# A change to a kernel

A Trainium2 kernel in raw Bass. Each change is traced through the code before it is run; then its result is given, and at the end why.

## The inputs

From the reference program:

~~~python
D_MODEL = 1024
BATCH = 1
SEQ = 512
DEPTH = 1
N_META = 16
CHUNK = 128
PAD = CHUNK - N_META
RET_HEADS = 4
RET_DK = D_MODEL // RET_HEADS
RET_DV = 2 * RET_DK
SB_HEADS = D_MODEL // 64
SB_DH = 64
D_FF = -(-8 * D_MODEL // (3 * 256)) * 256
ROPE_BASE = 10000.0
NORM_EPS = 1e-6
GN_EPS = 1e-5
PROJ_SPLIT = (
    RET_HEADS * RET_DK,
    RET_HEADS * RET_DK,
    RET_HEADS * RET_DV,
    RET_HEADS * RET_DV,
    SB_HEADS * SB_DH,
    SB_HEADS * SB_DH,
    SB_HEADS * SB_DH,
    D_MODEL,
    D_MODEL,
)
PROJ_WIDTH = sum(PROJ_SPLIT)
HEAD_DIM = 64
MIX_WIDTH = D_MODEL
W_A = MIX_WIDTH // 2
W_B = MIX_WIDTH - W_A
N_HEADS_A = W_A // HEAD_DIM
N_HEADS_B = W_B // HEAD_DIM
CONV_A_WIDTH = 3
CONV_B_WIDTH = 31
IN_PROJ_WIDTH = 3 * W_A + 2 * W_B
D_FF_2 = ((8 * D_MODEL // 3 + 255) // 256) * 256
RMS_EPS = 1e-6
LN_EPS = 1e-5
_drawn_inputs = setup_inputs
def setup_inputs(seed=0):
    out = dict(first_inputs(seed))
    for name, value in second_inputs(seed + 1).items():
        if name != "x":
            out[name + "_2"] = value
    return out
def setup_inputs(seed=0):
    import zlib
    import numpy as np
    out = dict(_drawn_inputs(seed))
    spreads = {}
    factors = {'norm_mix_post': 2.669,
     'norm_ffn_pre': 2.716,
     'norm_ffn_post': 12.965,
     'conv_b_bias_2': 43.416,
     'ln_b_gain_2': 155.24,
     'ln_b_bias_2': 200.0,
     'pre_mix_norm_2': 4.566,
     'post_mix_norm_2': 15.38,
     'pre_ffn_norm_2': 3.675,
     'post_ffn_norm_2': 17.784,
     'meta_tokens_2': 2.678}
    for name, (base, spread) in spreads.items():
        noise = np.random.default_rng([zlib.crc32(name.encode()), seed]).standard_normal(out[name].shape)
        drawn = base * np.exp(spread * noise) if base else spread * noise
        out[name] = __import__('jax').numpy.asarray(drawn.astype(out[name].dtype))
    for name, factor in factors.items():
        out[name] = (out[name] * factor).astype(out[name].dtype)
    return out
~~~

## The kernel

This version passes the check below. Parts that the changes do not touch are left out, as marked.

~~~python
from contextlib import ExitStack
import numpy as np
import concourse.bass as bass
from concourse import mybir
F32 = mybir.dt.float32
F32R = mybir.dt.float32r
ACT = mybir.ActivationFunctionType
ALU = mybir.AluOpType
P = 128
D = 1024
DT = D // P
SEQ = 512
META = 16
# ... lines 14 to 27 left out
BLOCKS = SEQ // P
KEY_OFF = [0, 512, 896, 1152]
KEY_LEN = [SEQ - P * b for b in range(BLOCKS)]
PACKED = sum(KEY_LEN)
KEY_BANK = [0, 1, 2, 2]
KEY_COL = [0, 0, 0, 256]
PARTS = [(0, 0, 512), (1, 512, 384), (2, 896, 384)]
# ... lines 35 to 90 left out
class Steps:
    def __init__(self, sem, names):
        self.sem, self.names, self.n = sem, list(names), 0
        self.index = {x: k for k, x in enumerate(self.names)}
        assert len(self.index) == len(self.names)
    def at(self, name, i=0):
        return self.index[name] + 1 + len(self.names) * i
    def step(self, name):
        want = self.names[self.n % len(self.names)]
        assert name == want, (name, want)
        self.n += 1
        return self.sem, 1
def build(nc, units, xfm, meta2, consts, dec, vecs, out):
# ... lines 104 to 106 left out
    def sem(name):
        return ctx.enter_context(nc.semaphore(name))
# ... lines 109 to 118 left out
    psum = ctx.enter_context(nc.psum_tensor("psum", [P, 8, 512], F32))
# ... lines 120 to 134 left out
    V_hi = sb("V_hi", [P, 2 * BLOCKS, 3, SB_DH], F32R, quad)
    V_lo = sb("V_lo", [P, 2 * BLOCKS, 3, SB_DH], F32R, quad)
    sp = sb("sp", [P, PACKED], F32, quad)
    sp_hi = sb("sp_hi", [P, PACKED], F32R, quad)
    sp_lo = sb("sp_lo", [P, PACKED], F32R, quad)
    sp_all_hi = sb("sp_all_hi", [P, SEQ], F32R, quad)
    sp_all_lo = sb("sp_all_lo", [P, SEQ], F32R, quad)
    a_f = sb("a_f", [P, PACKED], F32, quad)
    a_hi = sb("a_hi", [P, PACKED], F32R, quad)
    a_lo = sb("a_lo", [P, PACKED], F32R, quad)
# ... lines 145 to 170 left out
    S_f = sb("S_f", [P, PACKED], F32, head)
    S_hi = sb("S_hi", [P, PACKED], F32R, head)
    S_lo = sb("S_lo", [P, PACKED], F32R, head)
# ... lines 174 to 210 left out
    w_hi_ready = sem("w_hi_ready")
    w_lo_ready = sem("w_lo_ready")
    strip_done = sem("strip_done")
    strip_free = sem("strip_free")
    x_in = [sem(f"x_in{n}") for n in range(4)]
    vec_in = sem("vec_in")
    ones_ready = sem("ones_ready")
    x_loaded = sem("x_loaded")
    decay_loaded = sem("decay_loaded")
    memset_done = sem("memset_done")
    keys_padded = sem("keys_padded")
    stored = sem("stored")
    sq_done = sem("sq_done")
    sq_added = sem("sq_added")
    std_ready = sem("std_ready")
    norm_scaled = sem("norm_scaled")
    x_hi_ready = sem("x_hi_ready")
    x_lo_ready = sem("x_lo_ready")
    post_done = sem("post_done")
    km_ready = sem("km_ready")
    qk_act = Steps(sem("qk_act"), ["K_hi0", "K_hi1", "Q_hi"])
    mk_act = Steps(sem("mk_act"), ["m_abs", "m_exp", "m_ln", "m_hi", "am_exp", "am_hi"])
    mk_dve = Steps(sem("mk_dve"), ["m_sp", "m_lo", "am_lo"])
    mk_pe = Steps(sem("mk_pe"), ["m_scores", "m_rows", "y_meta"])
    y_out = sem("y_out")
    y_hi_ready = sem("y_hi_ready")
    y_lo_ready = sem("y_lo_ready")
# ... lines 238 to 246 stand in the diff
    r_act = Steps(sem("r_act"), ["V_hi0", "VM_hi0", "V_hi1", "V_hi2", "VM_hi1", "V_hi3",
                                 "S_hi", "SM_hi", "g_sig0", "g_sig1", "g_sig2", "g_sig3",
                                 "y_sq0", "y_sq1", "y_sq2", "y_sq3", "ln", "std",
                                 "z_hi0", "z_hi1", "z_hi2", "z_hi3"])
    r_dve = Steps(sem("r_dve"), ["V_lo0", "V_lo2", "S0", "S1", "S2", "S3", "SM", "S_lo", "SM_lo",
                                 "y0", "y1", "y2", "y3", "ys1", "ys2", "ys3",
                                 "yc0", "yc1", "yc2", "yc3", "sqs1", "sqs2", "sqs3", "yg",
                                 "z0", "z1", "z_lo0", "z2", "z_lo1", "z3", "z_lo2", "z_lo3"])
    r_pe = Steps(sem("r_pe"), ["scores", "y", "mean", "var"])
    premixed = sem("premixed")
    mixed = sem("mixed")
    quad_ready = sem("quad_ready")
    gate_used = sem("gate_used")
    m_split_hi = sem("m_split_hi")
    m_split_lo = sem("m_split_lo")
    f_act = Steps(sem("f_act"), ["sig0", "sig1", "M_hi"])
    f_dve = Steps(sem("f_dve"), ["act0", "act1", "prod", "M_lo"])
    eps_ready = sem("eps_ready")
    eps_added = sem("eps_added")
    acc_zero = sem("acc_zero")
    ret_zero = sem("ret_zero")
    c_act = Steps(sem("c_act"), ["y_hi0", "y_hi1", "y_hi2", "y_hi3", "zsq0", "zsq1", "zsq2", "zsq3", "ln", "std",
                                 "sig0", "lin0", "sig1", "lin1", "zhi0", "sig2", "lin2", "zhi1",
                                 "sig3", "lin3", "zhi2", "zhi3"])
    short = [f"ca{c}_{k}" for k in range(TAPS_A) for c in range(2)]
    c_dve = Steps(sem("c_dve"), ["pad", "glu0", "glu1", "glu2", "glu3", "u0", "u1"] + short + ["ya0", "ya1", "u2", "u3"]
                  + ["2nd" + x for x in short] + ["ya2", "ya3"]
                  + [f"{x}{t}" for x in ("zc", "zn", "yb") for t in range(CT)])
    c_pe = Steps(sem("c_pe"), [f"{x}{t}" for x in ("mean", "var") for t in range(CT)])
    y2_ready = sem("y2_ready")
    conv_step = sem("conv_step")
    def place_of(u, ring):
        for phase in ("ffn0", "ffn0_2"):
            n = u - START[phase][0] if type(u) is int else -1
# ... lines 281 to 292 left out
    def as_f32(ap):
        return ap.bitcast(F32)
# ... lines 295 to 308 left out
    def _(sync):
# ... lines 310 to 321 left out
        def load(u, slot):
            sync.wait_ge(w_hi_ready, u - 1)
            sync.wait_ge(w_lo_ready, u - 1)
# ... lines 325 to 358 left out
    def _(pool):
        nc.gpsimd.memset(ones[:, :], 1.0).then_inc(ones_ready, 1)
        pool.wait_ge(x_lo_ready, DT)
        for r in range(2):
            other = slice(SB_DH * (1 - r), SB_DH * (2 - r))
            for n, x in enumerate((K_hi, K_lo)):
                if r or n:
                    pool.wait_ge(keys_padded, 2 * r + n)
                nc.gpsimd.memset(as_f32(x[other, :, r, :]), 0.0).then_inc(keys_padded, 1)
        for n, x in enumerate((VM_hi[MROWS:P, :, :], VM_lo[MROWS:P, :, :], m_hi[MROWS:P, :], m_lo[MROWS:P, :])):
            pool.wait_ge(keys_padded, 4 + n)
            nc.gpsimd.memset(as_f32(x), 0.0).then_inc(keys_padded, 1)
        pool.wait_ge(keys_padded, 8)
# ... lines 372 to 375 left out
        for x in (RVM_hi, RVM_lo, SM_hi, SM_lo):
            nc.gpsimd.memset(as_f32(x[:, :]), 0.0).then_inc(ret_zero, 1)
# ... lines 378 to 381 left out
    def _(pe):
# ... lines 383 to 388 left out
        def take(at, s, after_wide=None):
            if after_wide is not None and after_wide < 3:
                pe.wait_ge(strip_free, at.strip(s) - (1, 2, 2)[after_wide])
            elif not (type(at.strip(s)) is int and at.strip(s) < at.depth):
                pe.wait_ge(strip_free, at.strip(s) + 1 - at.depth)
        def unit(at, j, s, kind, width, x, cs=None, ready=None, after_wide=False):
            pe.wait_ge(w_lo_ready, at.unit(j) + 1)
            w = [ring3(r[at.ring(j)], kind) for r in (w_hi, w_lo)]
            tiles = {"P": 8, "R": 4, "D": 2}[kind]
            cs = range(STRIPS[kind]) if cs is None else cs
            groups = [cs[:2]] + [[c] for c in cs[2:]] if ready else [[c] for c in cs]
            halves = [(0, HALF), (HALF, FULL)] if width == FULL else [(META, FULL)]
            for group in groups:
                for c in group:
                    take(at, s + c, c if after_wide else None)
                for k in range(tiles):
                    if ready and group is groups[0]:
                        pe.wait_ge(*ready(k))
                    for c in group:
                        for n, (a, b) in enumerate(halves):
# ... lines 409 to 417 left out
        def sums(n, width, ks=range(DT)):
# ... lines 419 to 421 left out
            for k in ks:
                pe.wait_ge(sq_done, DT * n + k + 1)
                for hf, (a, b) in enumerate(halves):
# ... lines 425 to 435 left out
        def keep_warm(n, bank=5):
# ... lines 437 to 444 left out
        ALL = slice(None)
        def value_strip(at, j, s, half, meta):
            pe.wait_ge(w_lo_ready, at.unit(j) + 1)
            take(at, s)
            w = [ring3(r[at.ring(j)], "P") for r in (w_hi, w_lo)]
            parts = [(0, n * 256, split(X_hi, X_lo, ALL, ALL, slice(META + b * P, META + (b + 1) * P)))
                     for n, b in enumerate((2 * half, 2 * half + 1))]
            for nb, col, x in parts:
                for k in range(DT):
                    end = half == 1 and x is parts[-1][2] and k == DT - 1
                    mm3(psum[:, at.bank(s) + nb, col:col + 256], (x[0][:, k], x[1][:, k]),
                        (w[0][:, k, :], w[1][:, k, :]), k == 0 and col == 0, k == DT - 1,
                        (strip_done, 1) if end else None)
            if half == 0:
                rows = meta.stop - meta.start
                for k in range(DT):
                    for y in w:
                        m = nc.tensor.matmul(psum[0:rows, at.bank(s) + 1, 0:256], XM[:, k, meta], y[:, k, :],
                                             start=k == 0 and y is w[0], stop=k == DT - 1 and y is w[1],
                                             skip_group_check=True)
                m.then_inc(strip_done, 1)
        def key_strip(at, j, s, ready=None, first=False):
            pe.wait_ge(w_lo_ready, at.unit(j) + 1)
            take(at, s)
            w = [ring3(r[at.ring(j)], "P") for r in (w_hi, w_lo)]
            for k in range(DT):
                if ready:
                    pe.wait_ge(*ready(k))
                last = k == DT - 1
                for n, (a, b) in enumerate(((0, HALF), (HALF, FULL))):
                    mm3(psum[:, at.bank(s) + n, 0:HALF], [y[:, k, 0:P] for y in w], from_x(k, a, b),
                        k == 0, last, (strip_done, 1) if last and n else None)
                if first:
                    mm3(psum[:, at.bank(s + 1), :], [y[:, k, P:2 * P] for y in w], from_x(k, META, FULL),
                        k == 0, last, (strip_done, 1) if last else None)
# ... lines 480 to 486 stand in the diff
                    split(Q_hi, Q_lo, ALL, t, slice(b * P, SEQ)), b < 3, False)
                m = nc.tensor.matmul(psum[:, 4 + KEY_BANK[b], KEY_COL[b]:KEY_COL[b] + P],
                                     cmat[:, C_IDENT, :], cmat[:, C_BLOCKED, :], start=False, stop=False,
# ... lines 490 to 497 stand in the diff
                        m = nc.tensor.matmul(psum[:, 4 + KEY_BANK[b], c0:c0 + KEY_LEN[b2]],
# ... lines 499 to 505 stand in the diff
                mk_pe.step("m_scores"))
        def meta_logs(r, p, g):
            if r == 0:
                pe.wait_ge(mk_dve.sem, mk_dve.at("m_lo", p))
                for x in (m_hi, m_lo):
                    nc.tensor.matmul(psum[0:MROWS, 7, :], cmat[:, C_TRI_META, 0:MROWS], x[:, :], start=False,
                                     stop=False, skip_group_check=True)
            pe.wait_ge(hd_dve.sem, hd_dve.at("all_lo", g))
            for x in (sp_all_hi, sp_all_lo):
                m = nc.tensor.matmul(psum[0:MROWS, 7, :], cmat[:, C_ROWS + r, 0:MROWS], x[:, :], start=False,
                                     stop=False, skip_group_check=True)
# ... lines 517 to 530 stand in the diff
                mk_pe.step("y_meta"))
        def quad_body(at, i, has_d, has_next):
            g, p = 4 * i, 2 * i
            dj, ds = 2, 4
            nj, ns = (3, 12) if has_d else (2, 4)
            value_strip(at, 0, 0, 0, slice(0, MROWS))
            logs(g)
            value_strip(at, 0, 1, 1, None)
            meta_logs(0, p, g)
            scores(0, 1, at, 1, g + 1)
            pe.wait_ge(v_dve.sem, v_dve.at("VM_lo", i))
            pe.wait_ge(strip_free, at.strip(1) + 1)
            outputs(0, 0, g, p)
            key_strip(at, 1, 2)
            logs(g + 1)
            unit(at, 1, 2, "P", SEQ, from_x, [1])
            meta_logs(1, p, g + 1)
            outputs(0, 1, g + 1, p)
            scores(1, 0, at, 3, g + 2)
            meta_outputs(0, p)
            meta_scores(1, p + 1)
            y = seq_of(Y_hi, Y_lo)
            if has_d:
                pe.wait_ge(y_lo_ready, p)
                unit(at, dj, ds, "D", SEQ, y, range(4))
            else:
                keep_warm(24, 2)
            logs(g + 2)
            if has_d:
                unit(at, dj, ds, "D", SEQ, y, range(4, 8))
            meta_logs(0, p + 1, g + 2)
            scores(1, 1, at, 3, g + 3)
            outputs(1, 0, g + 2, p + 1)
            if has_next:
                key_strip(at, nj, ns)
            else:
                pe.wait_ge(strip_free, at.strip(11) + 1)
                keep_warm(20, 2)
            logs(g + 3)
            if has_next:
                unit(at, nj, ns, "P", SEQ, from_x, [1])
            meta_logs(1, p + 1, g + 3)
            outputs(1, 1, g + 3, p + 1)
            if has_next:
                scores(0, 0, at, ns + 1, g + 4)
            meta_outputs(1, p + 1)
            if has_next:
                meta_scores(0, p + 2)
        at = Place("quad_start")
# ... lines 580 to 588 stand in the diff
        quad_body(Place("quad_last"), QUADS - 1, True, False)
        pe.wait_ge(y_lo_ready, 2 * QUADS)
        unit(Place("quad_end"), 0, 0, "D", SEQ, seq_of(Y_hi, Y_lo))
        def gates(phase):
            def body(i):
                at = Place(phase, i, 2, 4)
                for j in range(2):
                    unit(at, j, 2 * j, "P", SEQ, from_x)
            loop(pe, 2, body)
        def ret_scores(i):
            pe.wait_ge(t_dve.sem, t_dve.at("k_meta", i))
            for b in range(BLOCKS):
                for t in range(2):
                    mm3(psum[:, 4 + KEY_BANK[b], KEY_COL[b]:KEY_COL[b] + KEY_LEN[b]],
                        split(RK_hi, RK_lo, ALL, t, slice(META + b * P, META + (b + 1) * P)),
                        split(RQ_hi, RQ_lo, ALL, t, slice(b * P, SEQ)), t == 0 and b < 3, t == 1)
            for t in range(2):
                mm3(psum[0:2 * META, 7, :],
                    split(RKM_hi, RKM_lo, ALL, t, ALL),
                    split(RQ_hi, RQ_lo, ALL, t, ALL), t == 0, t == 1,
                    r_pe.step("scores") if t else None)
        def mean():
            nc.tensor.matmul(psum[:, 4, :], ones[:, :], S_f[:, 0:SEQ], start=True, stop=True)\
                .then_inc(*r_pe.step("mean"))
# ... lines 613 to 615 left out
        def head_body(at, i, has_next):
            for n in range(2):
                for half in range(2):
                    value_strip(at, n, 2 * n + half, half, slice(META, 3 * META))
# ... lines 620 to 622 left out
            for e in range(4):
                for b in range(BLOCKS):
                    mm3(psum[:, 4 + e, b * P:SEQ],
                        split(VZ_hi, VZ_lo, ALL, b, slice(e * P, (e + 1) * P)),
                        split(S_hi, S_lo, ALL, slice(KEY_OFF[b], KEY_OFF[b] + KEY_LEN[b])),
                        b == 0, False)
                mm3(psum[:, 4 + e, :], split(RVM_hi, RVM_lo, ALL, slice(e * P, (e + 1) * P)),
# ... lines 630 to 649 left out
        at = Place("head0")
# ... lines 651 to 664 left out
        def ffn(tag, n):
            def up_first(at, ready):
                for j in range(2):
                    pe.wait_ge(w_lo_ready, at.unit(j) + 1)
# ... lines 669 to 700 left out
        at = Place("conv_b")
        for j in range(4):
            unit(at, j, 2 * j, "P", FULL, from_x, None, counted(x_lo_ready, 2 * DT) if j == 0 else None)
        at = Place("conv_a")
# ... lines 705 to 707 left out
        at = Place("w_out2_a")
# ... lines 709 to 720 left out
        at = Place("w_out2_b").four()
# ... lines 722 to 729 left out
    def _(act):
        def a(out_, in_, f, **kw):
            return nc.scalar.activation(out_, in_, f, **kw)
        def split_hi(at, j):
            act.wait_ge(w_loaded[at.ring(j)], 16 * (at.loads(j) + 1))
            a(place_of(at.unit(j) + 2, at.ring(j))[0], w_raw[at.ring(j)][:, :], ACT.Copy).then_inc(w_hi_ready, 1)
        def strips(at, s, n=1):
            act.wait_ge(strip_done, at.strip(s) + n)
        def norm(n, src, width, k_split=None, first=None):
# ... lines 739 to 761 left out
            a(dst, dst, ACT.Exp, scale=-0.5).then_inc(std_ready, 1)
            if n % 4 == 2:
                a(eps_v[:, :], ps, ACT.Identity, scale=NORM_EPS / P, bias=g_col("eps_v", 0)).then_inc(eps_ready, 1)
            if k_split is not None:
                for k in range(DT):
                    act.wait_ge(norm_scaled, scaled(n) + k + 1)
                    a(X_hi[:, k, 0:width] if width == FULL else X_hi[:, k, META:FULL],
                      normed[:, k % 2, 0:width], ACT.Copy).then_inc(x_hi_ready, 1)
# ... lines 770 to 776 left out
                if then:
                    then(k)
            return src
        def use(functions):
            act.preload_act_table_set({"ln, exp": "natural_log_exp_and_others",
                                       "sigmoid": "sigmoid_and_others"}[functions])
        norm(0, squares(0, lambda k: h[:, k, :], FULL, lambda k: act.wait_ge(x_in[k // 2], 16)), FULL, 0)
        act.wait_ge(consts_in, 16 * 2)
        a(cmat[:, :, :].rearrange("p a b -> p (a b)"), acc[:, 0:2, :].rearrange("p a b -> p (a b)")[:, 0:N_CMAT * P],
          ACT.Copy).then_inc(cmat_ready, 1)
        H1, H0 = slice(SEQ, PACKED), slice(0, SEQ)
        def softplus(g):
            act.wait_ge(hd_pe.sem, hd_pe.at("scores", g))
            for n in (1, 2, 0):
                bank, off, w = PARTS[n]
                a(sp[:, off:off + w], psum[:, 4 + bank, 0:w], ACT.Abs).then_inc(*hd_act.step(f"abs{n}"))
            for n, cols, ready in ((1, H1, "abs2"), (0, H0, "abs0")):
                act.wait_ge(hd_act.sem, hd_act.at(ready, g))
                a(sp[:, cols], sp[:, cols], ACT.Exp, scale=-1.0).then_inc(*hd_act.step(f"exp{n}"))
            for n, cols in ((1, H1), (0, H0)):
                act.wait_ge(hd_act.sem, hd_act.at(f"exp{n}", g))
                a(sp[:, cols], sp[:, cols], ACT.Ln, bias=g_col("one", 0)).then_inc(*hd_act.step(f"ln{n}"))
            for n, cols, ready in ((1, H1, "sp2"), (0, H0, "sp0")):
                act.wait_ge(hd_dve.sem, hd_dve.at(ready, g))
                a(sp_hi[:, cols], sp[:, cols], ACT.Copy).then_inc(*hd_act.step(f"hi{n}"))
# ... lines 802 to 812 stand in the diff
            act.wait_ge(mk_act.sem, mk_act.at("m_abs", p))
            a(m_f[0:MROWS, :], m_f[0:MROWS, :], ACT.Exp, scale=-1.0).then_inc(*mk_act.step("m_exp"))
            act.wait_ge(mk_act.sem, mk_act.at("m_exp", p))
            a(m_f[0:MROWS, :], m_f[0:MROWS, :], ACT.Ln, bias=g_col("one", 0)[0:MROWS]).then_inc(*mk_act.step("m_ln"))
            act.wait_ge(mk_dve.sem, mk_dve.at("m_sp", p))
            a(m_hi[0:MROWS, :], m_f[0:MROWS, :], ACT.Copy).then_inc(*mk_act.step("m_hi"))
        def meta_weights(p):
            act.wait_ge(mk_pe.sem, mk_pe.at("m_rows", p))
            a(m_f[0:MROWS, :], psum[0:MROWS, 7, :], ACT.Exp).then_inc(*mk_act.step("am_exp"))
            act.wait_ge(mk_act.sem, mk_act.at("am_exp", p))
            a(m_hi[0:MROWS, :], m_f[0:MROWS, :], ACT.Copy).then_inc(*mk_act.step("am_hi"))
        def key_hi(t, at, s, p):
            strips(at, s)
            for r in range(2):
                own = slice(SB_DH * r, SB_DH * (r + 1))
                a(wide(K_hi[own, t, r, :]), strip_view(at.bank(s), FULL)[own], ACT.Copy)\
                    .then_inc(*qk_act.step(f"K_hi{r}"))
        def query_hi(t, at, s):
            strips(at, s)
            a(Q_hi[:, t, :], psum[:, at.bank(s), :], ACT.Copy, scale=SB_DH ** -0.5).then_inc(*qk_act.step("Q_hi"))
        def value_hi(at, half):
            strips(at, half)
            a(V_hi[:, 4 * half:4 * half + 4, 0:3:2, :],
              psum[:, at.bank(half), :].rearrange("p (a r c) -> p a r c", r=2, c=SB_DH), ACT.Copy)\
                .then_inc(*v_act.step(f"V_hi{half}"))
            if half == 0:
                act.wait_ge(strip_free, at.strip(0) + 1)
                a(VM_hi[0:MROWS, :, :], VM[0:MROWS, :, :], ACT.Copy).then_inc(*v_act.step("VM_hi"))
        def y_hi(t, p):
            act.wait_ge(y_out, p + 1)
            a(Y_hi[:, t, :], Y[:, :], ACT.Copy).then_inc(y_hi_ready, 1)
# ... lines 844 to 860 left out
            split_hi(at, 1)
            meta_softplus(p + 1)
            weights(g + 2)
            if has_d:
                strips(at, 11)
                split_hi(at, 2)
            y_hi(0, p)
            softplus(g + 3)
            if has_next:
                key_hi(0, at, ns, p + 2)
            weights(g + 3)
            if has_next:
                query_hi(0, at, ns + 1)
            meta_weights(p + 1)
            if has_next:
                split_hi(at, nj)
        at = Place("quad_start")
        act.wait_ge(x_lo_ready, DT)
        a(XM[:, :, 0:2 * META].rearrange("p k (r m) -> p k r m", r=2),
          as_f32(X_lo[:, :, 0:META]).unsqueeze(2).broadcast_to([P, DT, 2, META]), ACT.Copy).then_inc(quad_ready, 1)
        a(XM[:, :, 2 * META:3 * META], as_f32(X_hi[:, :, 0:META]), ACT.Copy).then_inc(quad_ready, 1)
        act.wait_ge(ones_ready, 1)
        for x in (V_hi, V_lo):
            a(x[:, :, 1, :], ones[:, 0:SB_DH].unsqueeze(1).broadcast_to([P, 2 * BLOCKS, SB_DH]), ACT.Copy,
              scale=0.0).then_inc(quad_ready, 1)
        key_hi(0, at, 0, 0)
        query_hi(0, at, 1)
        split_hi(at, 0)
        quad_body(Place("quad_first"), 0, False, True)
        with act.Fori(1, QUADS - 1) as i:
            quad_body(Place("quads", i, 4, 14, first=1), i, True, True)
        quad_body(Place("quad_last"), QUADS - 1, True, False)
        y_hi(1, 2 * QUADS - 1)
        at = Place("quad_end")
        strips(at, 7)
        split_hi(at, 0)
        def gates(phase):
            use("sigmoid")
            act.wait_ge(strip_free, START[phase][1])
            def body(i):
                at = Place(phase, i, 2, 4)
                for j in range(2):
                    for c in range(2):
                        strips(at, 2 * j + c)
                        if i or j:
                            act.wait_ge(gate_used, 4 * i + 2 * j + c - 1)
                        a(sig[:, c, 0:SEQ], strip_view(at.bank(2 * j + c), SEQ), ACT.Sigmoid).then_inc(strip_free, 1)
                    split_hi(at, j)
            loop(act, 2, body, 2)
        def turned_hi(x, hi, width, i):
            for t in range(2):
                act.wait_ge(t_dve.sem, t_dve.at(f"{x}_r{t + 1}", i))
                a(hi[:, t, :], turned[:, t, 0:width], ACT.Copy).then_inc(*t_act.step(f"R{x.upper()}_hi{t}"))
        def gate_hi(at, m):
            strips(at, 8 + m)
            a(gate[:, m, 0:SEQ], strip_view(at.bank(8 + m), SEQ), ACT.Sigmoid).then_inc(strip_free, 1)
        def head_body(at, i, has_next):
            for n in range(2):
                for half in range(2):
                    s = 2 * n + half
                    strips(at, s)
                    a(VZ_hi[:, 2 * half:2 * half + 2, 256 * n:256 * (n + 1)],
                      psum[:, at.bank(s), :].rearrange("p (b c) -> p b c", b=2), ACT.Copy)\
                        .then_inc(*r_act.step(f"V_hi{s}"))
                    if half == 0:
                        a(RVM_hi[0:2 * META, 256 * n:256 * (n + 1)], psum[0:2 * META, at.bank(s) + 1, 0:256], ACT.Copy)\
# ... lines 927 to 929 left out
            a(S_hi[:, :], S_f[:, :], ACT.Copy).then_inc(*r_act.step("S_hi"))
            act.wait_ge(r_dve.sem, r_dve.at("SM", i))
            a(SM_hi[0:2 * META, :], SM_f, ACT.Copy).then_inc(*r_act.step("SM_hi"))
# ... lines 933 to 963 left out
            a(r_std[:, :], r_std[:, :], ACT.Exp, scale=-0.5).then_inc(*r_act.step("std"))
            for e in range(4):
                act.wait_ge(r_dve.sem, r_dve.at(f"z{e}", i))
                a(VZ_hi[:, e, :], RY[:, e, :], ACT.Copy).then_inc(*r_act.step(f"z_hi{e}"))
# ... lines 968 to 979 left out
        at = Place("head0")
# ... lines 981 to 988 left out
        at = Place("head_out")
        for k in range(DT):
            act.wait_ge(mixed, k + 1)
            a(X_hi[:, k, META:FULL], acc[:, k, :], ACT.Copy).then_inc(m_split_hi, 1)
# ... lines 993 to 1004 left out
        def pre_ffn(n, s, gain, at):
            def split_first(k):
                act.wait_ge(post_done, DT * (n // 2 - 1) + k + 1)
                a(X_hi[:, k, META:FULL], h[:, k, META:FULL], ACT.Copy, scale=g_col(gain, k)).then_inc(x_hi_ready, 1)
# ... lines 1009 to 1011 left out
        def ffn(tag, n):
# ... lines 1013 to 1021 left out
            def hidden(i, slot):
                a(M_hi[:, slot, :, :], silu_a[:, :, :], ACT.Copy).then_inc(*f_act.step("M_hi"))
# ... lines 1024 to 1049 left out
        at = Place("conv_b")
        def take(at, s, n, f, dst, free=None):
# ... lines 1052 to 1059 left out
        for half in range(2):
            take(at, 4 * half, FULL, ACT.Sigmoid, conv_sig, (c_dve.sem, c_dve.at("glu1")) if half else None)
            split_hi(at, 2 * half)
            take(at, 4 * half + 2, FULL, ACT.Copy, glu_val, (c_dve.sem, c_dve.at("glu1")) if half else None)
            split_hi(at, 2 * half + 1)
        at = Place("conv_a")
        for half in range(2):
            for j, (dst, n, free) in enumerate(((c_in, FULL, (y2_ready, 2)), (u_in, FULL, (y2_ready, 2)), (b_in, SEQ, (y2_ready, 2)))):
                take(at, 6 * half + 2 * j, n, ACT.Copy, dst, free if half else None)
                if j < 2:
                    split_hi(at, 3 * half + j)
            for t in (2 * half, 2 * half + 1):
                act.wait_ge(c_dve.sem, c_dve.at(f"ya{t}"))
                a(y2_hi[:, t, :], c_in[:, t % 2, 0:SEQ], ACT.Copy).then_inc(*c_act.step(f"y_hi{t}"))
            split_hi(at, 3 * half + 2)
        at = Place("w_out2_a")
        for j in range(2):
            for m in range(4 * j, 4 * j + 4):
                strips(at, m)
                a(acc[:, m, :], strip_view(at.bank(m), SEQ), ACT.Copy).then_inc(strip_free, 1)
# ... lines 1080 to 1089 left out
        a(std[:, 0:SEQ], std[:, 0:SEQ], ACT.Exp, scale=-0.5).then_inc(*c_act.step("std"))
        use("sigmoid")
        def z_hi(t):
            act.wait_ge(c_dve.sem, c_dve.at(f"yb{t}"))
            a(y2_hi[:, CT + t, :], z[:, t, :], ACT.Copy).then_inc(*c_act.step(f"zhi{t}"))
# ... lines 1095 to 1104 left out
        at = Place("w_out2_b")
# ... lines 1106 to 1117 left out
    def _(dve):
        v = nc.vector
        def split_lo(at, j):
            dve.wait_ge(w_hi_ready, at.unit(j) + 3)
            hi, lo = place_of(at.unit(j) + 2, at.ring(j))
            v.tensor_tensor(lo, w_raw[at.ring(j)][:, :], as_f32(hi), ALU.subtract).then_inc(w_lo_ready, 1)
        def strips(at, s, n=1):
# ... lines 1125 to 1127 left out
        def norm_split(n, s, width, gain):
            dve.wait_ge(std_ready, 2 * n + 2)
            cols = slice(0, FULL) if width == FULL else slice(META, FULL)
            def lo(k):
                dve.wait_ge(x_hi_ready, DT * s + k + 1)
                v.tensor_tensor(X_lo[:, k, cols], normed[:, k % 2, 0:width], as_f32(X_hi[:, k, cols]),
                                ALU.subtract).then_inc(x_lo_ready, 1)
            for k in range(DT):
                if k >= 2:
                    dve.wait_ge(x_lo_ready, DT * s + k - 1)
                stt(normed[:, k % 2, 0:width], h[:, k, cols], g_col(gain, k), std[:, 0:width],
# ... lines 1139 to 1147 left out
                dve.wait_ge(norm_scaled, scaled(n) + k + 1)
                v.tensor_tensor(h[:, k, META:FULL], h[:, k, META:FULL], normed[:, k % 2, 0:SEQ], ALU.add)\
                    .then_inc(post_done, 1)
                if then:
                    then(k)
        def first_split(u):
            dve.wait_ge(w_loaded[u], 16)
            v.tensor_copy(w_hi[u][:, :], w_raw[u][:, :]).then_inc(w_hi_ready, 1)
            dve.wait_ge(w_hi_ready, u + 1)
            v.tensor_tensor(w_lo[u][:, :], w_raw[u][:, :], as_f32(w_hi[u][:, :]), ALU.subtract)\
                .then_inc(w_lo_ready, 1)
        def add_squares(n, k):
            dve.wait_ge(sq_done, DT * n + k + 1)
            if k > 1:
                dve.wait_ge(sq_added, DT * n + k - 1)
            dst = sq_sum if n % 2 else h_sq[:, :]
            v.tensor_tensor(dst, dst, sq[:, k % 2, 0:SEQ], ALU.add).then_inc(sq_added, 1)
        def add_and_split(n, s, post, pre, at):
            def split(k):
                dve.wait_ge(x_hi_ready, DT * s + k + 1)
                stt(X_lo[:, k, META:FULL], h[:, k, META:FULL], g_col(pre, k), as_f32(X_hi[:, k, META:FULL]),
                    ALU.mult, ALU.subtract).then_inc(x_lo_ready, 1)
                if 1 < k:
                    add_squares(n + 1, k - 1)
# ... lines 1172 to 1183 stand in the diff
                first()
            for n in (1, 2, 0):
                bank, off, w = PARTS[n]
                if n != 2:
                    dve.wait_ge(hd_act.sem, hd_act.at(f"ln{n}", g))
                stt(sp[:, off:off + w], psum[:, 4 + bank, 0:w], 0.0, sp[:, off:off + w], ALU.max, ALU.add)\
                    .then_inc(*hd_dve.step(f"sp{n}"))
            for n, cols in ((1, slice(SEQ, PACKED)), (0, slice(0, SEQ))):
                dve.wait_ge(hd_act.sem, hd_act.at(f"hi{n}", g))
                v.tensor_tensor(sp_lo[:, cols], sp[:, cols], as_f32(sp_hi[:, cols]), ALU.subtract)\
                    .then_inc(*hd_dve.step(f"sp_lo{n}"))
            if then:
                then()
            for b in range(1, BLOCKS):
                dve.wait_ge(hd_dve.sem, hd_dve.at(f"all{b - 1}" if b > 1 else "sp_lo0", g))
                v.tensor_tensor(sp[:, b * P:SEQ], sp[:, b * P:SEQ], sp[:, KEY_OFF[b]:KEY_OFF[b] + KEY_LEN[b]],
                                ALU.add).then_inc(*hd_dve.step(f"all{b}"))
        def weights(g):
# ... lines 1202 to 1210 stand in the diff
            dve.wait_ge(mk_act.sem, mk_act.at("m_hi", p))
            v.tensor_tensor(m_lo[0:MROWS, :], m_f[0:MROWS, :], as_f32(m_hi[0:MROWS, :]), ALU.subtract).then_inc(*mk_dve.step("m_lo"))
        def meta_weights(p):
            dve.wait_ge(mk_act.sem, mk_act.at("am_hi", p))
            v.tensor_tensor(m_lo[0:MROWS, :], m_f[0:MROWS, :], as_f32(m_hi[0:MROWS, :]), ALU.subtract).then_inc(*mk_dve.step("am_lo"))
        def y_take(p):
            dve.wait_ge(mk_pe.sem, mk_pe.at("y_meta", p))
            if not (type(p) is int and p == 0):
                dve.wait_ge(y_lo_ready, p)
            v.tensor_copy(Y[:, :], psum[:, 3, :]).then_inc(y_out, 1)
        def y_lo(t, p):
            dve.wait_ge(y_hi_ready, p + 1)
            v.tensor_tensor(Y_lo[:, t, :], Y[:, :], as_f32(Y_hi[:, t, :]), ALU.subtract).then_inc(y_lo_ready, 1)
        def key_lo(t, at, s, p):
            for r in range(2):
                own = slice(SB_DH * r, SB_DH * (r + 1))
                dve.wait_ge(qk_act.sem, qk_act.at(f"K_hi{r}", p))
# ... lines 1228 to 1235 stand in the diff
                          as_f32(K_hi[:, t, :, 0:META]).unsqueeze(1).broadcast_to(twice))
            v.tensor_copy(KM_lo[:, :].rearrange("p (h r m) -> p h r m", h=2, r=2),
                          as_f32(K_lo[:, t, :, 0:META]).unsqueeze(1).broadcast_to(twice)).then_inc(km_ready, 1)
        def query_lo(t, at, s, p):
            dve.wait_ge(qk_act.sem, qk_act.at("Q_hi", p))
            stt(Q_lo[:, t, :], psum[:, at.bank(s), :], SB_DH ** -0.5, as_f32(Q_hi[:, t, :]), ALU.mult, ALU.subtract)\
                .then_inc(strip_free, 1)
        def value_lo(at, half, i):
            dve.wait_ge(v_act.sem, v_act.at(f"V_hi{half}", i))
            blocks = (slice(None), slice(4 * half, 4 * half + 4), slice(0, 3, 2), slice(None))
            ins = v.tensor_tensor(V_lo[blocks],
                                  psum[:, at.bank(half), :].rearrange("p (a r c) -> p a r c", r=2, c=SB_DH),
                                  as_f32(V_hi[blocks]), ALU.subtract)
            if half:
                ins.then_inc(strip_free, 1)
                return
            ins.then_inc(*v_dve.step("V_lo0"))
            own = slice(0, MROWS)
            v.tensor_tensor(VM[own, :, :], psum[own, at.bank(0) + 1, 0:2 * P].rearrange("p (t c) -> p t c", t=2),
                            mask_v[own, :].unsqueeze(1).broadcast_to([MROWS, 2, P]), ALU.mult)\
                .then_inc(strip_free, 1)
            dve.wait_ge(v_act.sem, v_act.at("VM_hi", i))
            v.tensor_tensor(VM_lo[own, :, :], VM[own, :, :], as_f32(VM_hi[own, :, :]), ALU.subtract)\
                .then_inc(*v_dve.step("VM_lo"))
        def add_up(dst, at, s, ms, norm=None):
            for n, m in enumerate(ms):
# ... lines 1262 to 1271 left out
        def quad_body(at, i, has_d, has_next):
# ... lines 1273 to 1282 left out
            softplus(g + 1)
            key_lo(1, at, 2, p + 1)
            weights(g + 1)
            query_lo(1, at, 3, p + 1)
            meta_weights(p)
            y_take(p)
            softplus(g + 2, has_d and (lambda: add_up(acc, at, 4, range(2))),
                     has_d and (lambda: add_up(acc, at, 6, range(2, 4))))
            meta_softplus(p + 1)
            if has_d:
                add_up(acc, at, 8, range(4, 6))
            split_lo(at, 1)
            weights(g + 2)
            if has_d:
                add_up(acc, at, 10, range(6, 8))
                split_lo(at, 2)
            y_lo(0, p)
            softplus(g + 3)
            if has_next:
                key_lo(0, at, ns, p + 2)
            weights(g + 3)
            if has_next:
                query_lo(0, at, ns + 1, p + 2)
            meta_weights(p + 1)
            y_take(p + 1)
# ... lines 1308 to 1317 stand in the diff
        with dve.Fori(1, QUADS - 1) as i:
            quad_body(Place("quads", i, 4, 14, first=1), i, True, True)
        quad_body(Place("quad_last"), QUADS - 1, True, False)
        y_lo(1, 2 * QUADS - 1)
        at = Place("quad_end")
        add_up(acc, at, 0, range(8))
        split_lo(at, 0)
        def gates(phase, use_gate):
            for j in range(4):
                at = Place(phase)
                for c in range(2):
                    m = 2 * j + c
                    dve.wait_ge(strip_free, at.strip(m) + 1)
                    use_gate(m, sig[:, c, 0:SEQ])
                split_lo(at, j)
        def first_tile(x, s, width, at):
            fold = wide if width == FULL else (lambda ap: ap)
            cos, sin = (fold(rot[:, n, FULL - width:]) for n in range(2))
            strips(at, s)
            v.tensor_tensor(fold(turned[:, 0, 0:width]), strip_view(at.bank(s), width), cos, ALU.mult)\
                .then_inc(*t_dve.step(f"{x}_cos"))
            v.tensor_tensor(fold(turned[:, 1, 0:width]), strip_view(at.bank(s), width), sin, ALU.mult)\
                .then_inc(strip_free, 1)
        def second_tile(x, s, width, at, i, hi, lo):
            fold = wide if width == FULL else (lambda ap: ap)
# ... lines 1343 to 1349 left out
            v.tensor_tensor(turned[:, 0, 0:width], turned[:, 0, 0:width], spare[0], ALU.subtract)\
# ... lines 1351 to 1355 left out
            v.tensor_tensor(lo[:, :, :], turned[:, :, 0:width], as_f32(hi[:, :, :]), ALU.subtract)\
                .then_inc(*t_dve.step(f"{x}_lo"))
        def meta_keys(i):
            dve.wait_ge(t_dve.sem, t_dve.at("k_lo", i))
            twice = [P, 2, 2, META]
            v.tensor_copy(RKM_hi[:, :, :].rearrange("p t (h m) -> p t h m", h=2),
                          as_f32(RK_hi[:, :, 0:META]).unsqueeze(2).broadcast_to(twice))
            v.tensor_copy(RKM_lo[:, :, :].rearrange("p t (h m) -> p t h m", h=2),
                          as_f32(RK_lo[:, :, 0:META]).unsqueeze(2).broadcast_to(twice))\
                .then_inc(*t_dve.step("k_meta"))
        def head_body(at, i, has_next):
            dve.wait_ge(r_pe.sem, r_pe.at("scores", i))
            dve.wait_ge(decay_loaded, 16 * (i + 1))
            for n in range(2):
                for half in range(2):
                    s = 2 * n + half
                    dve.wait_ge(r_act.sem, r_act.at(f"V_hi{s}", i))
                    blocks = (slice(None), slice(2 * half, 2 * half + 2), slice(256 * n, 256 * (n + 1)))
                    ins = v.tensor_tensor(VZ_lo[blocks], psum[:, at.bank(s), :].rearrange("p (b c) -> p b c", b=2),
                                          as_f32(VZ_hi[blocks]), ALU.subtract)
                    if half:
                        ins.then_inc(strip_free, 1)
                    else:
                        ins.then_inc(*r_dve.step(f"V_lo{s}"))
                        dve.wait_ge(r_act.sem, r_act.at(f"VM_hi{n}", i))
                        cols = slice(256 * n, 256 * (n + 1))
                        v.tensor_tensor(RVM_lo[0:2 * META, cols], psum[0:2 * META, at.bank(s) + 1, 0:256],
                                        as_f32(RVM_hi[0:2 * META, cols]), ALU.subtract)\
                            .then_inc(strip_free, 1)
                split_lo(at, n)
            for b in range(BLOCKS):
# ... lines 1387 to 1392 left out
            v.tensor_tensor(S_lo[:, :], S_f[:, :], as_f32(S_hi[:, :]), ALU.subtract).then_inc(*r_dve.step("S_lo"))
            dve.wait_ge(r_act.sem, r_act.at("SM_hi", i))
            v.tensor_tensor(SM_lo[0:2 * META, :], SM_f, as_f32(SM_hi[0:2 * META, :]), ALU.subtract)\
# ... lines 1396 to 1432 left out
            def z_lo(e):
                dve.wait_ge(r_act.sem, r_act.at(f"z_hi{e}", i))
                v.tensor_tensor(VZ_lo[:, e, :], RY[:, e, :], as_f32(VZ_hi[:, e, :]), ALU.subtract)\
# ... lines 1436 to 1460 left out
        at = Place("head0")
# ... lines 1462 to 1476 left out
        at = Place("head_out").four()
        def mixed_lo(m):
            dve.wait_ge(m_split_hi, m + 1)
            v.tensor_tensor(X_lo[:, m, META:FULL], acc[:, m, :], as_f32(X_hi[:, m, META:FULL]), ALU.subtract)\
# ... lines 1481 to 1507 left out
        def ffn(tag, n):
# ... lines 1509 to 1526 left out
            def hidden_lo(i, slot):
                dve.wait_ge(f_act.sem, f_act.at("M_hi", i))
                v.tensor_tensor(M_lo[:, slot, :, :], silu_a[:, :, :], as_f32(M_hi[:, slot, :, :]), ALU.subtract)\
# ... lines 1530 to 1605 left out
        def y_a_lo(half):
            for c in range(2):
                t = 2 * half + c
                dve.wait_ge(c_act.sem, c_act.at(f"y_hi{t}"))
                v.tensor_tensor(y2_lo[:, t, :], c_in[:, c, 0:SEQ], as_f32(y2_hi[:, t, :]), ALU.subtract)\
# ... lines 1611 to 1651 left out
        def z_lo(t):
            dve.wait_ge(c_act.sem, c_act.at(f"zhi{t}"))
            v.tensor_tensor(y2_lo[:, CT + t, :], z[:, t, :], as_f32(y2_hi[:, CT + t, :]), ALU.subtract)\
# ... lines 1655 to 1662 left out
        at = Place("w_out2_b").four()
# ... lines 1664 to 1690 left out
    half = RET_DK // 2
# ... lines 1692 to 1789 left out
~~~

## The check

Each version is built for the chip and then run in the instruction-level simulator with its race detector on. The run must end, and the outputs must be finite and agree with the reference within bounds. A version can fail by a data race, a semaphore race, a deadlock, NaN or inf, wrong values, a read of memory that it has not written, or a refusal by the build. The simulator fills memory that was never written with NaN and refuses most reads of bytes that still belong to an earlier tile. The race detector takes semaphore waits and drains, with what follows from them, as order. Queue order serves between TensorE's matmuls and transposes, except in the row-tile case below; on another engine it does not order a compute instruction's write after an earlier compute instruction's read, whatever the distance. It also counts as data races, when nothing orders them, two engines on one PSUM bank and 32-partition quadrant, reads included; two matmuls from different row tiles of one tiling mode into one bank and quadrant; and two Pool instructions in which different Q7 cores both read or both write the same 16 partitions, the cores being counted from each operand's start partition. A wait on an engine's compute instruction covers its earlier compute instructions. Most reads of SBUF or PSUM bytes last written under another tensor's name are refused, padding included.

## Change 1, to the kernel above

~~~diff
--- before.py
+++ after.py
@@ -238,9 +238,9 @@
     v_act = Steps(sem("v_act"), ["V_hi0", "VM_hi", "V_hi1"])
     v_dve = Steps(sem("v_dve"), ["V_lo0", "VM_lo"])
     hd_act = Steps(sem("hd_act"), ["abs1", "abs2", "abs0", "exp1", "exp0", "ln1", "ln0", "hi1", "hi0", "all_hi",
-                                   "a_part0", "a_part1", "a_part2", "a_hi"])
-    hd_dve = Steps(sem("hd_dve"), ["sp1", "sp2", "sp0", "sp_lo1", "sp_lo0", "all1", "all2", "all3", "all_lo", "a_lo"])
-    hd_pe = Steps(sem("hd_pe"), ["scores", "logs"])
+                                   "a_part1", "a_part2", "a_hi1", "a_part0", "a_hi0"])
+    hd_dve = Steps(sem("hd_dve"), ["sp1", "sp2", "sp0", "sp_lo1", "sp_lo0", "all1", "all2", "all3", "all_lo", "a_lo1", "a_lo0"])
+    hd_pe = Steps(sem("hd_pe"), ["scores", "logs1", "logs0"])
     t_act = Steps(sem("t_act"), ["RQ_hi0", "RQ_hi1", "RK_hi0", "RK_hi1"])
     t_dve = Steps(sem("t_dve"), ["q_cos", "q_sin", "q_r1", "q_r2", "q_lo",
                                  "k_cos", "k_sin", "k_r1", "k_r2", "k_lo", "k_meta"])
@@ -480,7 +480,7 @@
         def scores(t, r, at, s, g):
             pe.wait_ge(strip_free, at.strip(s) + 1)
             if not (type(g) is int and g == 0):
-                pe.wait_ge(hd_act.sem, hd_act.at("a_part2", g - 1))
+                pe.wait_ge(hd_act.sem, hd_act.at("a_part0", g - 1))
             for b in range(BLOCKS):
                 dst = psum[:, 4 + KEY_BANK[b], KEY_COL[b]:KEY_COL[b] + KEY_LEN[b]]
                 mm3(dst, split(K_hi, K_lo, ALL, t, r, slice(META + b * P, META + (b + 1) * P)),
@@ -490,8 +490,8 @@
                                      skip_group_check=True)
             m.then_inc(*hd_pe.step("scores"))
         def logs(g):
-            pe.wait_ge(hd_dve.sem, hd_dve.at("sp_lo0", g))
-            for b in range(BLOCKS):
+            for b in (1, 2, 3, 0):
+                pe.wait_ge(hd_dve.sem, hd_dve.at("sp_lo1" if b else "sp_lo0", g))
                 for b2 in range(b, BLOCKS):
                     c0 = KEY_COL[b] + P * (b2 - b)
                     for x in (sp_hi, sp_lo):
@@ -499,7 +499,8 @@
                                              cmat[:, C_TRI if b2 == b else C_ALL, :],
                                              x[:, KEY_OFF[b2]:KEY_OFF[b2] + KEY_LEN[b2]],
                                              start=False, stop=False, skip_group_check=True)
-            m.then_inc(*hd_pe.step("logs"))
+                if b in (3, 0):
+                    m.then_inc(*hd_pe.step("logs1" if b else "logs0"))
         def meta_scores(t, p):
             pe.wait_ge(km_ready, p + 1)
             mm3(psum[0:MROWS, 7, :], (KM_hi[:, :], KM_lo[:, :]), split(Q_hi, Q_lo, ALL, t, ALL), True, False,
@@ -517,14 +518,16 @@
             if r == 1:
                 m.then_inc(*mk_pe.step("m_rows"))
         def outputs(t, r, g, p):
-            pe.wait_ge(hd_dve.sem, hd_dve.at("a_lo", g))
+            pe.wait_ge(hd_dve.sem, hd_dve.at("a_lo1", g))
             if r == 0 and not (type(p) is int and p == 0):
                 pe.wait_ge(y_out, p)
-            for b in range(BLOCKS):
+            for b in (1, 2, 3, 0):
+                if b == 0:
+                    pe.wait_ge(hd_dve.sem, hd_dve.at("a_lo0", g))
                 vw = [x[:, 2 * b + t, r:r + 2, :].rearrange("p a c -> p (a c)") for x in (V_hi, V_lo)]
                 mm3(psum[:, 3, b * P:SEQ], vw,
                     split(a_hi, a_lo, ALL, slice(KEY_OFF[b], KEY_OFF[b] + KEY_LEN[b])),
-                    r == 0 and b == 0, False)
+                    r == 0 and b == 1, False)
         def meta_outputs(t, p):
             pe.wait_ge(mk_dve.sem, mk_dve.at("am_lo", p))
             mm3(psum[:, 3, :], split(VM_hi, VM_lo, ALL, t, ALL), (m_hi[:, :], m_lo[:, :]), False, True,
@@ -580,9 +583,10 @@
         key_strip(at, 0, 0, counted(x_lo_ready, 0), True)
         pe.wait_ge(cmat_ready, 1)
         pe.wait_ge(quad_ready, 4)
-        pe.wait_ge(keys_padded, 8)
+        pe.wait_ge(keys_padded, 4)
         scores(0, 0, at, 1, 0)
         meta_scores(0, 0)
+        pe.wait_ge(keys_padded, 8)
         quad_body(Place("quad_first"), 0, False, True)
         with pe.Fori(1, QUADS - 1) as i:
             quad_body(Place("quads", i, 4, 14, first=1), i, True, True)
@@ -802,11 +806,13 @@
         def weights(g):
             act.wait_ge(hd_dve.sem, hd_dve.at("all3", g))
             a(sp_all_hi[:, :], sp[:, 0:SEQ], ACT.Copy).then_inc(*hd_act.step("all_hi"))
-            act.wait_ge(hd_pe.sem, hd_pe.at("logs", g))
-            for n, (bank, off, w) in enumerate(PARTS):
-                a(a_f[:, off:off + w], psum[:, 4 + bank, 0:w], ACT.Exp).then_inc(*hd_act.step(f"a_part{n}"))
-            act.wait_ge(hd_act.sem, hd_act.at("a_part2", g))
-            a(a_hi[:, :], a_f[:, :], ACT.Copy).then_inc(*hd_act.step("a_hi"))
+            for half, cols, parts in ((1, H1, (1, 2)), (0, H0, (0,))):
+                act.wait_ge(hd_pe.sem, hd_pe.at(f"logs{half}", g))
+                for n in parts:
+                    bank, off, w = PARTS[n]
+                    a(a_f[:, off:off + w], psum[:, 4 + bank, 0:w], ACT.Exp).then_inc(*hd_act.step(f"a_part{n}"))
+                act.wait_ge(hd_act.sem, hd_act.at(f"a_part{parts[-1]}", g))
+                a(a_hi[:, cols], a_f[:, cols], ACT.Copy).then_inc(*hd_act.step(f"a_hi{half}"))
         def meta_softplus(p):
             act.wait_ge(mk_pe.sem, mk_pe.at("m_scores", p))
             a(m_f[0:MROWS, :], psum[0:MROWS, 7, :], ACT.Abs).then_inc(*mk_act.step("m_abs"))
@@ -1172,12 +1178,12 @@
             norm_add(n, s - 1, post, lambda k: split(k - 1) if k else None)
             split(DT - 1)
             split_lo(at, 1)
-        for u in range(2):
-            first_split(u)
+        first_split(0)
         dve.wait_ge(vec_in, 16)
         for n in range(4):
             dve.wait_ge(x_in[n], 16)
         norm_split(0, 0, FULL, "pre_mix")
+        first_split(1)
         dve.wait_ge(consts_in, 16 * 2)
         def softplus(g, first=None, then=None):
             if first:
@@ -1202,9 +1208,10 @@
             dve.wait_ge(hd_act.sem, hd_act.at("all_hi", g))
             v.tensor_tensor(sp_all_lo[:, :], sp[:, 0:SEQ], as_f32(sp_all_hi[:, :]), ALU.subtract)\
                 .then_inc(*hd_dve.step("all_lo"))
-            dve.wait_ge(hd_act.sem, hd_act.at("a_hi", g))
-            v.tensor_tensor(a_lo[:, :], a_f[:, :], as_f32(a_hi[:, :]), ALU.subtract)\
-                .then_inc(*hd_dve.step("a_lo"))
+            for half, cols in ((1, slice(SEQ, PACKED)), (0, slice(0, SEQ))):
+                dve.wait_ge(hd_act.sem, hd_act.at(f"a_hi{half}", g))
+                v.tensor_tensor(a_lo[:, cols], a_f[:, cols], as_f32(a_hi[:, cols]), ALU.subtract)\
+                    .then_inc(*hd_dve.step(f"a_lo{half}"))
         def meta_softplus(p):
             dve.wait_ge(mk_act.sem, mk_act.at("m_ln", p))
             stt(m_f[0:MROWS, :], psum[0:MROWS, 7, :], 0.0, m_f[0:MROWS, :], ALU.max, ALU.add).then_inc(*mk_dve.step("m_sp"))
@@ -1228,8 +1235,11 @@
                 ins = v.tensor_tensor(wide(K_lo[own, t, r, :]), strip_view(at.bank(s), FULL)[own],
                                       wide(as_f32(K_hi[own, t, r, :])), ALU.subtract)
             ins.then_inc(strip_free, 1)
-            if not (type(p) is int and p == 0):
-                dve.wait_ge(mk_pe.sem, mk_pe.at("m_scores", p - 1))
+            if type(p) is int and p == 0:
+                return
+            dve.wait_ge(mk_pe.sem, mk_pe.at("m_scores", p - 1))
+            meta_keys_of(t, at, s)
+        def meta_keys_of(t, at, s):
             dve.wait_ge(strip_free, at.strip(s) + 1)
             twice = [P, 2, 2, META]
             v.tensor_copy(KM_hi[:, :].rearrange("p (h r m) -> p h r m", h=2, r=2),
@@ -1308,10 +1318,11 @@
             if has_next:
                 split_lo(at, nj)
         dve.wait_ge(quad_ready, 4)
-        dve.wait_ge(keys_padded, 8)
         at = Place("quad_start")
         key_lo(0, at, 0, 0)
         query_lo(0, at, 1, 0)
+        dve.wait_ge(keys_padded, 4)
+        meta_keys_of(0, at, 0)
         split_lo(at, 0)
         quad_body(Place("quad_first"), 0, False, True)
         dve.wait_ge(memset_done, 1)
~~~

### Trace

1. The hunks, in order.
 - Steps lists: `hd_act` goes from 14 to 15 names, `hd_dve` from 10 to 11, `hd_pe` from 2 to 3.
 - `scores`: waits `a_part0` of g-1 in place of `a_part2`; it writes banks 4, 5, 6.
 - `logs`: block order 1, 2, 3, 0, a wait per block on `sp_lo1` or `sp_lo0`, increments `logs1` and `logs0`.
 - `outputs`: same block order into bank 3, start moved to b == 1, two waits.
 - PE start: `keys_padded` 4 before `scores`, 8 after `meta_scores`.
 - ACT `weights`: two halves of `a_f` and `a_hi`.
 - DVE start: `first_split(1)` moved behind `norm_split`; touches `w_raw[1]`, `w_hi[1]`, `w_lo[1]`, `w_hi_ready`, `w_lo_ready`.
 - DVE `weights`: two halves of `a_lo`.
 - `key_lo`: for integer p == 0 it returns early; `meta_keys_of` is new.
 - DVE quad start: `keys_padded` 4 after `query_lo`, then `meta_keys_of(0, at, 0)`.

2. Steps order. ACT emits `all_hi`, `a_part1`, `a_part2`, `a_hi1`, `a_part0`, `a_hi0`, which is the tail of the new list. DVE emits `all_lo`, `a_lo1`, `a_lo0`. PE emits `scores`, `logs1` after b=3, `logs0` after b=0. The assert in `step` holds, and `at` follows the list length.

3. Does `logs` on blocks 1 to 3 touch anything unready? It reads `sp_hi`/`sp_lo` columns 512 to 1279, which are H1. `sp_lo1` comes after DVE's wait on `hi1`, so both are written. It writes banks 5 and 6. DVE's `sp1`, `sp2`, `sp0` precede `sp_lo1`, and those stand after ACT's Abs, so reads of banks 4 to 6 are over. Block 0 reads all 1280 columns after `sp_lo0`, which is later than `sp_lo1`. Closed.

4. Does ACT's Exp collide with PE? After `logs1` ACT reads banks 5 and 6, while PE writes only bank 4 in block 0 (`KEY_BANK[0]` = 0). Bank 4 is read after `logs0`. The next `scores` waits `a_part0`, the last Exp, and a wait covers ACT's earlier instructions. Closed.

5. Reuse of `a_f`, `a_hi`, `a_lo` across g. ACT's `a_part1` of g+1 waits `logs1` of g+1; PE got there through `sp_lo1` of g+1, after DVE's `a_lo0` of g. DVE's `a_lo1` and `a_lo0` waited on ACT's `a_hi1` and `a_hi0`, so ACT's own reads of `a_f` are ordered too. PE's `outputs` of g stands before `logs(g + 1)` in `quad_body` for g, g+1, g+2 and g+3, so `a_hi` is not overwritten early. `a_lo1` reads H1 while ACT writes H0. Closed.

6. Reuse of `sp`. Abs of g+1 waits `scores` of g+1, which PE issues after `meta_logs` of g with its wait on `all_lo`. Both readers of `sp` are covered. Closed.

7. Is the bank 3 accumulation still right? With r == 0 the first block writes columns 128 to 511 with start. The Trainium skill's PSUM page states that first_mm clears the written-bits of the whole 2 KiB bank on the written quadrants. Blocks 2 and 3 add. Block 0 covers 0 to 511: columns 0 to 127 have clear bits and are overwritten, the rest add. Its later products add. r == 1 has no start, and `V` is read after the `VM_lo` and `strip_free` waits. Values agree; `y_out` guards the restart. Closed.

8. Padding. Each Pool memset waits for the one before, so `keys_padded` 4 means all four K memsets. `scores(0, 0)` reads K only, and KM is copied from K by DVE after the same 4. VM and m rows from MROWS up are needed first in `meta_logs` and `meta_outputs`, after PE's wait on 8. DVE and ACT write only rows 0 to MROWS-1 of VM and m, disjoint from Pool. `meta_keys_of` waits `strip_free` 1, which `key_lo` gives, so K_lo is complete; PE's `meta_scores` waits `km_ready`. Closed.

9. The moved `first_split(1)`. It does `v.tensor_copy(w_hi[u][:, :], ...).then_inc(w_hi_ready, 1)` and then `dve.wait_ge(w_hi_ready, u + 1)`, that is ≥ 2. Who else increments `w_hi_ready`? ACT, in `split_hi`, with `.then_inc(w_hi_ready, 1)`. Its first use is `split_hi(at, 0)` at `quad_start`, for unit 2. Question: is this ACT increment held behind DVE's copy of unit 1?

10. ACT's path there. It waits `x_lo_ready` DT = 8, `ones_ready`, `strip_done` 1 and 2 in `key_hi` and `query_hi`, then `w_loaded[at.ring(0)]`. In the old order x_lo_ready = 8 stood after both `first_split` calls on DVE, which ordered everything. Now 8 comes from `norm_split`, ahead of `first_split(1)`, and no longer covers it.

11. Could the strips restore the order? PE's first `key_strip` waits `w_lo_ready` `at.unit(0) + 1` = 1, given by `first_split(0)`, and `x_lo_ready` up to 8. Its strips 0 and 1 are integers within the depth, by the printed `take`. So `strip_done` 1 and 2 can come with unit 1 unsplit.

12. Could the load restore it? `load(u, slot)` waits `w_hi_ready` u-1 and `w_lo_ready` u-1: for u = 2 both are 1. So unit 2 can arrive after `first_split(0)` alone. The remainder of the sync stream is left out, and no printed wait there ties load 2 to unit 1.

13. Consequence. DVE's copy of unit 1 and ACT's copy of unit 2 both may raise `w_hi_ready` from 1 to 2. DVE's wait for 2 can be met by ACT's increment while its own copy is in flight; then the subtract would read an unfinished `w_hi[1]`. In likely time DVE comes first, since ACT still has the last k-step of two strips and two copies to go, so values would probably be right. The lack of order remains: ACT's increment is ordered neither with the wait nor with DVE's increment. Load 3's wait for `w_hi_ready` ≥ 2 has the same weakness, though its `w_lo_ready` ≥ 2 does require unit 1.

14. Does the move hang? `first_split(1)` needs only `w_loaded[1]` and its own increment; PE needs unit 1 only in `quad_first`. No cycle.

15. Weighing. The halved softmax path, the bank 3 start and the padding close. The fault is the shared `w_hi_ready`, unprotected once `x_lo_ready` = 8 no longer follows `first_split(1)`. It is a matter of order rather than schedule, so the detector should meet it at the start, near the first `split_hi`. The forecast is a semaphore race on `w_hi_ready`; an ordering wait in the omitted sync lines is the main way it could pass.

Verdict before the run: it fails with a semaphore race (chance of passing: 22 in 100).

### Result

The version failed with a semaphore race.

~~~text
SemaphoreRace: Activation (I-7209) increments semaphore 105:w_hi_ready from 2 to 3 and is not ordered after SP (I-81)'s wait for it >= 2, which can be met by DVE (I-8816) (incremented it to 2) and also by this update: on hardware the wait may pass after either.
~~~

## Trying a fix

Step 13 found this: SP's wait for `w_hi_ready` >= 2 is load 3's, DVE's update to 2 is `first_split(1)`'s copy, and Activation's update from 2 to 3 is `split_hi(at, 0)`'s. ACT must observe DVE's second increment first; a wait there keeps the moved split.

~~~diff
--- before.py
+++ after.py
@@ -892,4 +892,5 @@
         key_hi(0, at, 0, 0)
         query_hi(0, at, 1)
+        act.wait_ge(w_hi_ready, 2)
         split_hi(at, 0)
         quad_body(Place("quad_first"), 0, False, True)
~~~

Before ACT's first increment the count reaches 2 only through DVE's two copies, so that increment now follows everything the waits of SP and DVE for 2 counted. No cycle forms: `first_split(1)` follows `norm_split`, whose ACT inputs precede the new wait, and otherwise needs `w_loaded[1]`. No count changes. The remaining risk is a hidden fault in the earlier padding waits or the halved `logs` path, both of which close on the printed lines. Chance of passing: 88 in 100.

The patched version passed the check.

The run confirms that ACT's wait for `w_hi_ready` 2 removes the race and that no second fault shows; the patched version was not run on a chip. It cures the fault and keeps the whole change. It gives up only ACT's freedom to split unit 2 before DVE's copy of unit 1 lands. The same wait before `key_hi(0, at, 0, 0)` would serve, but would hold two more functions. "Load 3's" rests partly on left-out SP lines: likely.

## Why change 1 failed

For a wait for at least a count, another increment is safe when it is ordered after the wait or after the increments that the wait counted; the message applies that rule. Before the change `act.wait_ge(x_lo_ready, DT)` gave the second kind of order, since both splits stood ahead of `norm_split` on DVE and a wait covers earlier instructions.

On a chip, SP's pair alone seems harmless, because `load` next waits `w_lo_ready`, raised only by DVE. But `dve.wait_ge(w_hi_ready, u + 1)` has the same weakness: it could pass on ACT's increment with the copy in flight, and the Trainium skill's VectorE page reports stale same-engine reads without a semaphore. That needs a late unit 1 (not run).

The trace in hindsight. Steps 9 to 12 decided it, and step 13 named SP's wait of load 3, the likely pair of the message. One step is false: step 13 says "two copies to go"; after `x_lo_ready` 8 ACT issues seven before its split: two of `XM`, one each for `V_hi` and `V_lo`, two of `K_hi`, one of `Q_hi`. The conclusion stands. Step 11 on depth, step 12 on the sync stream and step 14 on unit 1 rested partly on left-out lines; the result settles that no left-out wait orders the pair. The patched version's pass supports the closings on banks, halves and padding in the simulator. The trace named no second fault, and none showed.

To carry over. When an instruction that raises a semaphore is moved, list the other engines' increments of that semaphore and the waits for a count that the moved increment helps to reach. For each such wait, check that every increment it does not count is still ordered after the wait, or after the increments that the wait counts.
